# A change to a kernel

A Trainium2 kernel in Tile. Each change is traced through the code before it is run; then its result is given, and at the end why.

## The inputs

From the reference program:

~~~python
D_MODEL = 2048
BATCH = 1
SEQ = 256
DEPTH = 2
CHUNK = 64
N_MIXERS = 4
EPS = 1e-6
N_MOD = 6
CONV_WIDTH = 31
GLA_HEADS = 4
GLA_DK = D_MODEL // (2 * GLA_HEADS)
GLA_DV = D_MODEL // GLA_HEADS
GLA_GATE_RANK = 16
GLA_GATE_TEMP = 16.0
RET_HEADS = 8
RET_DK = D_MODEL // RET_HEADS
RET_DV = 2 * RET_DK
ROPE_BASE = 10000.0
SGU_CHUNK = 128
SGU_HEADS = 8
SGU_WIDTH = 2 * D_MODEL
SGU_HEAD_DIM = SGU_WIDTH // SGU_HEADS
FFN_HIDDEN = 5632
FFN_CONV_WIDTH = 3
GLA_IN = 2 * GLA_HEADS * GLA_DK + 2 * GLA_HEADS * GLA_DV + GLA_GATE_RANK
RET_IN = 2 * RET_HEADS * RET_DK + 2 * RET_HEADS * RET_DV
kernel_name = 'hybrid_streaming_encoder_interleaved'
_drawn_inputs = setup_inputs
def setup_inputs(seed: int = 0) -> dict:
    key = jax.random.key(seed)
    ks = iter(jax.random.split(key, 32))
    f32 = jnp.float32
    def nrm(shape, scale):
        return jax.random.normal(next(ks), shape, f32) * scale
    D, F = D_MODEL, FFN_HIDDEN
    nA, nB, nC, nD = (_n_uses(m) for m in range(N_MIXERS))
    return {
        'x': nrm((BATCH, SEQ, D), 1.0),
        'c': nrm((BATCH, D), 1.0),
        'ada_w': nrm((DEPTH, D, N_MOD * D), 0.5 * D ** -0.5),
        'ada_b': nrm((DEPTH, N_MOD * D), 0.02),
        'norm_g': 1.0 + nrm((DEPTH, 4, D), 0.05),
        'ffn_w_in': nrm((DEPTH, D, 2 * F), D ** -0.5),
        'ffn_conv_w': nrm((DEPTH, FFN_CONV_WIDTH, F), FFN_CONV_WIDTH ** -0.5),
        'ffn_conv_b': nrm((DEPTH, F), 0.02),
        'ffn_w_out': nrm((DEPTH, F, D), F ** -0.5),
        'cm_w_in': nrm((nA, D, 2 * D), D ** -0.5),
        'cm_dw_w': nrm((nA, CONV_WIDTH, D), CONV_WIDTH ** -0.5),
        'cm_dw_b': nrm((nA, D), 0.02),
        'cm_ln_g': 1.0 + nrm((nA, D), 0.05),
        'cm_ln_b': nrm((nA, D), 0.05),
        'cm_w_out': nrm((nA, D, D), D ** -0.5),
        'gla_w_in': nrm((nB, D, GLA_IN), D ** -0.5),
        'gla_w_gate': nrm((nB, GLA_GATE_RANK, GLA_HEADS * GLA_DK), GLA_GATE_RANK ** -0.5),
        'gla_b_gate': nrm((nB, GLA_HEADS * GLA_DK), 0.1),
        'gla_norm_g': 1.0 + nrm((nB, GLA_DV), 0.05),
        'gla_w_out': nrm((nB, GLA_HEADS * GLA_DV, D), (GLA_HEADS * GLA_DV) ** -0.5),
        'ret_w_in': nrm((nC, D, RET_IN), D ** -0.5),
        'ret_w_out': nrm((nC, RET_HEADS * RET_DV, D), (RET_HEADS * RET_DV) ** -0.5),
        'sgu_w_in': nrm((nD, D, 2 * SGU_WIDTH), D ** -0.5),
        'sgu_ln_g': 1.0 + nrm((nD, SGU_WIDTH), 0.05),
        'sgu_ln_b': nrm((nD, SGU_WIDTH), 0.05),
        'sgu_w_s': nrm((nD, SGU_HEADS, SGU_CHUNK, SGU_CHUNK), SGU_CHUNK ** -0.5),
        'sgu_b_s': 1.0 + nrm((nD, SGU_HEADS, SGU_CHUNK), 0.1),
        'sgu_w_out': nrm((nD, SGU_WIDTH, D), SGU_WIDTH ** -0.5),
    }
def setup_inputs(seed=0):
    import zlib
    import numpy as np
    out = dict(_drawn_inputs(seed))
    spreads = {}
    factors = {'ffn_conv_b': 7.492,
     'cm_dw_b': 3.849,
     'cm_ln_g': 2.767,
     'cm_ln_b': 2.882,
     'gla_b_gate': 4.272,
     'gla_norm_g': 4.15}
    for name, (base, spread) in spreads.items():
        noise = np.random.default_rng([zlib.crc32(name.encode()), seed]).standard_normal(out[name].shape)
        drawn = base * np.exp(spread * noise) if base else spread * noise
        out[name] = __import__('jax').numpy.asarray(drawn.astype(out[name].dtype))
    for name, factor in factors.items():
        out[name] = (out[name] * factor).astype(out[name].dtype)
    return out
~~~

## The kernel

This version passes the check below. Parts that the changes do not touch are left out, as marked.

~~~python
from contextlib import ExitStack
import concourse.bass as bass
import concourse.tile as tile
from concourse import mybir
from concourse._compat import with_exitstack
F32 = mybir.dt.float32
F32R = mybir.dt.float32r
BF16 = mybir.dt.bfloat16
AF = mybir.ActivationFunctionType
ALU = mybir.AluOpType
P = 128
D = 2048
KT = D // P
T = 256
FH = 5632
NF = FH // P
CW = 31
FW = 3
CH = 64
# ... lines 20 to 30 stand in the diff
        "qk0 v0 decays0 factors0 "
        "qk1 v1 decays1 scores0 factors1 "
        "qk2 outputs0 v2 gate00 gate10 norm0 decays2 gated0 scores1 factors2 "
        "qk3 outputs1 v3 gate01 gate11 norm1 decays3 gated1 scores2 factors3 "
# ... lines 35 to 42 stand in the diff
C_DWB = C_AB + 2 * 6 * KT
C_LNG = C_DWB + KT
C_LNB = C_LNG + KT
C_FW = C_LNB + KT
C_FB = C_FW + 2 * FW * NF
C_BG = C_FB + 2 * NF
C_GN = C_BG + 8
NPAR = C_GN + 4
class Stream:
    def __init__(self, tc, ctx, items, ada_row, ada_col, raw_bufs=4, split_bufs=4):
# ... lines 53 to 57 left out
        self.raw = ctx.enter_context(tc.tile_pool(name="raw", bufs=raw_bufs))
        self.parts = ctx.enter_context(tc.tile_pool(name="parts", bufs=split_bufs))
        self.cols = None
        self.ahead = raw_bufs
        self.loaded = 0
        self.done = 0
        self.pos = 0
        self.raws = {}
        self.tiles = {}
        self.late = []
        self.spare = {}
        self.sums = []
        self.hold = None
        self.first = SPLIT_FIRST
        self.index = {it["key"]: i for i, it in enumerate(items)}
    def load(self, upto):
        while self.loaded < min(upto, len(self.items)):
            it = self.items[self.loaded]
            pool = self.cols if it["early"] else self.raw
# ... lines 77 to 80 left out
    def _process(self, i):
# ... lines 82 to 84 left out
        r = self.raws.pop(i)
        if it["kind"] != "w":
            self.late.append((it, r))
# ... lines 88 to 90 left out
        for s in range(0, it["n"], w):
            if it["key"] in self.spare:
                pool, tag = self.spare[it["key"]][:2]
                hi, lo = (pool.tile([P, w], F32R, tag=tag, name=f"{a}{i}_{s}") for a in ("hi", "lo"))
            else:
                hi = self.parts.tile([P, w], F32R, tag="hi", name=f"hi{i}_{s}")
                lo = self.parts.tile([P, w], F32R, tag="lo", name=f"lo{i}_{s}")
            with self.tc.high_priority(self.first):
                a, v = self.hold[0 if s == 0 else 1] if self.hold else (None, None)
                with self.tc.issue_after(a.ins) if a else ExitStack():
                    nc.scalar.copy(hi[:, :w], r[:, s : s + w])
                with self.tc.issue_after(v.ins) if v else ExitStack():
# ... lines 103 to 105 left out
        self.tiles[i] = (his, los, w)
# ... lines 107 to 131 left out
        for _ in range(n):
# ... lines 133 to 144 left out
class Later(list):
    def __init__(self, make):
        self.make = make
    def need(self, k):
        while len(self) <= min(k, KT - 1):
            self.extend(self.make(len(self)))
@with_exitstack
def trunk_kernel(ctx: ExitStack, tc: tile.TileContext, x, cvec, ccol, adar, adac, adah, par, taps, wgate,
                 cin, cout, gin, gv, gout, fin, fout, out):
    nc = tc.nc
    V, A, G = nc.vector, nc.scalar, nc.gpsimd
    PS = bass.MemoryType.PSUM
    const = ctx.enter_context(tc.tile_pool(name="const", bufs=1))
    hpool = ctx.enter_context(tc.tile_pool(name="hpool", bufs=16))
    ypool = ctx.enter_context(tc.tile_pool(name="ypool", bufs=8))
    dram = ctx.enter_context(tc.tile_pool(name="dram", bufs=2, space=bass.MemoryType.DRAM))
    small = ctx.enter_context(tc.tile_pool(name="small", bufs=2))
    psum1 = ctx.enter_context(tc.tile_pool(name="psum1", bufs=1, space=PS))
# ... lines 163 to 165 left out
    A.dma_start(out=pr[:, :C_DWB], in_=par[:, :C_DWB])
    ones = const.tile([P, P], F32, tag="ones", name="ones")
    G.memset(ones, 1.0)
    epsb = const.tile([P, 1], F32, tag="epsb", name="epsb")
    G.memset(epsb, EPS)
    onec = const.tile([P, 1], F32, tag="onec", name="onec")
    G.memset(onec, 1.0)
    cz = const.tile([P, KT, 32], F32, tag="cz", name="cz")
    G.memset(cz, 0.0)
    table = const.tile([P, 1], F32, tag="table", name="table")
    A.activation(table, onec, AF.Silu)
    A.activation(cz[:, :, 0], cc, AF.Silu)
    cb = const.tile([P, D], F32, tag="cb", name="cb")
    ident = const.tile([P, P], F32, tag="ident", name="ident")
    G.memset(ident, 1.0)
    G.affine_select(out=ident, in_=ident, pattern=[[-1, P]], compare_op=ALU.is_equal, fill=0.0, base=0, channel_multiplier=1)
    mask32 = const.tile([P, 32], F32, tag="mask32", name="mask32")
    V.tensor_add(mask32, ident[:, :32], ident[:, 32:64])
    V.tensor_add(mask32, mask32, ident[:, 64:96])
    V.tensor_add(mask32, mask32, ident[:, 96:])
    X = [[const.tile([P, 512], F32, tag=f"x{t}{c}", name=f"x{t}{c}") for c in range(4)] for t in range(2)]
    mod = {(l, m): const.tile([P, KT], F32, tag=f"m{l}{m}", name=f"m{l}{m}") for l in range(2) for m in range(6)}
    def pc(c, n=1):
        return pr[:, c : c + n]
    items = []
    def item(kind, key, src, n=D):
        early = key[0] == "col" or key[:2] == ("row", 0) and key[2] != 5
        items.append(dict(kind=kind, key=key, src=src, n=n, early=early))
    def wblk(key, src, n=2048):
        item("w", key, src, n)
    rows, cols = [], []
    def fill(n):
        for l, m, k in rows[:n]:
            item("row", ("row", l, m, k), adar[l, m * KT + k])
        del rows[:n]
    def fillc(n):
        for l, m, k, nk, i in cols[:n]:
            item("col", ("col", l, m, k, nk, i), adac[m, k // 4, i] if nk == 4 else adah[1 - m, k // 2, i])
        del cols[:n]
    def ada_step(s):
# ... lines 206 to 212 stand in the diff
        if kind == "col":
            cols.insert(0, (0, m, k0, nk, i))
            fillc(1)
# ... lines 216 to 223 stand in the diff
    n = 0
    for s, (k0, nk, j0, j1) in enumerate(STEPS):
        for i in range((j1 - j0) * nk // 8):
            wblk(("cin", s, i), cin[n])
            n += 1
            for a in range(ADA[s][i]):
                if ada and (s < 2 or s == 3 or s == 2 and a == 0):
                    put(ada.pop(0))
                else:
                    fill(1)
    assert not ada
    gap_cols = list(cols[:4])
    fillc(4)
# ... lines 237 to 244 stand in the diff
    def ffn_items(l):
        for g, (p0, np_) in enumerate(GROUPS):
            for j in range(p0, p0 + np_):
                wblk(("fa", l, j), fin[l, j])
                wblk(("fb", l, j), fin[l, NF + j])
                fill(j > 2)
            for c in range(4):
                for i in range(np_ // 4):
                    wblk(("fo", l, g, c, i), fout[l, p0 // 4 + i, c])
                    fill(g < len(GROUPS) - 1 or c < 3)
    rows += [(0, 5, k) for k in range(KT)]
    rows += [(1, m, k) for k in range(KT) for m in (1, 0)]
    rows += [(1, m, k) for m in (2, 3) for k in range(KT)]
    ffn_items(0)
    rows += [(1, 4, k) for k in range(KT)]
# ... lines 260 to 282 left out
    assert not rows
    rows += [(1, 5, k) for k in range(KT)]
    ffn_items(1)
    assert not rows
    def ada_row(key, r):
        _, l, m, k = key
        with tc.issue_after(apool["ln"].ins) if "ln" in apool and l == 0 else ExitStack():
            V.tensor_tensor_reduce(out=r, in0=r, in1=cb, scale=1.0, scalar=0.0, op0=ALU.mult, op1=ALU.add,
                                   accum_out=mod[l, m][:, k : k + 1])
    def ada_col(key, r):
        _, l, m, k0, nk, i = key
        n = nk * P
        if i == 0:
            apool["t"] = psum1.tile([P, 512], F32, tag="ada", name=f"ada{l}{m}{k0}")[:, :n]
        ps = apool["t"]
        per = D // n
        for j in range(per):
            kt = per * i + j
            with tc.issue_after(apool["tok"].ins) if "tok" in apool else ExitStack():
                nc.tensor.matmul(ps[32 * (j % 4) : 32 * (j % 4) + 32], cz[:, kt], r[:, j * n : (j + 1) * n],
                                 start=kt < 4, stop=kt >= KT - 4, tile_position=(0, 32 * (j % 4)))
        if i == KT // per - 1:
# ... lines 305 to 318 stand in the diff
    apool = {}
    st = Stream(tc, ctx, items, ada_row, ada_col)
    early = ExitStack()
    st.cols = early.enter_context(tc.tile_pool(name="cols", bufs=4))
    for t in range(2):
        st.load(t + 2)
        for c in range(4):
            nc.sync.dma_start(out=X[t][c], in_=x[t, :, c * 512 : (c + 1) * 512])
    st.load(5)
    nc.sync.dma_start(out=cb, in_=cvec.to_broadcast([P, D]))
    nc.sync.dma_start(out=pr[:, C_DWB:], in_=par[:, C_DWB:])
    pp = {"ps": ctx.enter_context(tc.tile_pool(name="psum", bufs=6, space=PS))}
    def mm_blocks(keys, act, nk=KT):
        parts = [st.get(key, 1 if key is keys[-1] else 0) for key in keys]
        pss = [pp["ps"].tile([P, 2 * T], F32, tag="ps", name="ps_" + "_".join(map(str, key))) for key in keys]
        run = 2 if isinstance(act, Later) and len(act) < nk else RUN
        for k0 in range(0, nk, run):
            if isinstance(act, Later):
                act.need(k0 + run + 2)
            for ps, (hi, lo) in zip(pss, parts):
                for k in range(k0, k0 + run):
                    nc.tensor.matmul(ps, hi(k * P), act[k], start=k == 0, stop=False)
                for k in range(k0, k0 + run):
                    nc.tensor.matmul(ps[:, :T], lo(k * P), act[k][:, :T], start=False, stop=k == nk - 1)
        return pss
    def mm_block(key, act, nk=KT):
        return mm_blocks([key], act, nk)[0]
    def evac(ps, dst):
        t = small.tile([P, T], F32, tag="t", name="t", bufs=3)[: ps.shape[0]]
        A.copy(t, ps[:, T:])
        V.tensor_add(dst, ps[:, :T], t)
    def split(src, dst):
        A.copy(dst[:, :T], src)
        V.tensor_sub(dst[:, T:], src, dst[:, :T].bitcast(F32))
    def token_squares(src, ss, t, c):
        junk = small.tile([P, 512], BF16, tag="sq", name="junk", bufs=3)
        return A.activation(junk, src, AF.Square, accum_out=ss[t][:, c : c + 1])
    def new_sums(name):
        return [small.tile([P, 4], F32, tag=f"ss{t}", name=f"ss{name}{t}") for t in range(2)]
    def token_rstd(ss, name):
        r = small.tile([P, 1], F32, tag="tr", name="tr" + name)
        V.tensor_reduce(r, ss, mybir.AxisListType.X, ALU.add)
        A.activation(r, r, AF.Sqrt, bias=epsb, scale=1.0 / D)
        V.reciprocal(r, r)
        return r
    def warm(func, src):
        d = small.tile([P, 1], F32, tag="warm", name="warm")
        A.activation(d, src[:, :1], func, scale=0.0, bias=onec)
    def rstd_of(acc, n, name):
        r = small.tile([P, T], F32, tag="rstd", name=name, bufs=1)
        A.activation(r, acc, AF.Sqrt, bias=epsb, scale=1.0 / n)
        V.reciprocal(r, r)
        return r
    def add_bias(l, m):
        ks = [k for k in range(KT) if ("row", l, m, k) in st.index]
        a, n = ks[0], len(ks)
        for k in range(0, KT, 4):
            if k not in ks:
                st.upto(("col", l, m, k, 4, 3))
        st.upto(("row", l, m, a + n - 1))
        V.tensor_add(mod[l, m][:, a : a + n], mod[l, m][:, a : a + n], pc(C_AB + l * 96 + m * KT + a, n))
    def scale_gain(l, which, sc, a=0, n=KT):
        g = pc(C_NG + l * 64 + which * KT + a, n)
        V.scalar_tensor_tensor(mod[l, sc][:, a : a + n], mod[l, sc][:, a : a + n], 1.0, g, ALU.add, ALU.mult)
    def token_diag(ss, name):
        r = token_rstd(ss, name)
        dg = small.tile([P, P], F32, tag="dgx", name="dgx" + name, bufs=2)
        apool["dg"] = V.tensor_scalar_mul(dg, ident, r)
        return dg
    def h_tiles(l, which, sh, sc, dg, ks):
        hs = []
        for k0 in ks[::2]:
            ps = pp["ps"].tile([P, 2, T], F32, tag="ps", name=f"ps_h{l}{which}_{k0}")
            for k in (k0, k0 + 1):
                for t in range(2):
                    nc.tensor.matmul(ps[:, k - k0, t * P : (t + 1) * P], X[t][k // 4][:, (k % 4) * P : (k % 4 + 1) * P],
                                     dg[t], start=True, stop=True)
            for k in (k0, k0 + 1):
                n = ps[:, k - k0]
# ... lines 398 to 408 stand in the diff
    def pre_norm(l, which, sh, sc, dg):
        add_bias(l, sh)
        add_bias(l, sc)
        scale_gain(l, which, sc)
        st.prepare(1, 0)
        st.hold = (None, apool["x"]), (apool["sq"], apool["dg"])
        st.prepare(2, 0)
        st.hold = None
        return Later(lambda k: h_tiles(l, which, sh, sc, dg, range(k, k + 2)))
    def gate_rows(l, which, gate, room=None):
        add_bias(l, gate)
        V.tensor_mul(mod[l, gate], mod[l, gate], pc(C_NG + l * 64 + which * KT, KT))
        row = dram.tile([KT, P], F32, tag="row", name=f"row{l}{which}")
        with nc.allow_non_contiguous_dma("2048 numbers"):
            G.dma_start(out=row.rearrange("k p -> p k"), in_=mod[l, gate])
        gs = []
        for c in range(4):
            g = room[c].rearrange("p (a b) -> p a b", b=P) if room else hpool.tile([P, 4, P], F32, tag="h", name=f"g{l}{which}{c}")
            G.dma_start(out=g, in_=row[4 * c : 4 * c + 4].unsqueeze(0).to_broadcast([P, 4, P]))
            gs.append(g.rearrange("p a b -> p (a b)"))
        return gs
    def token_products(pv, t, parts, act, kt, nk):
# ... lines 431 to 434 left out
        nc.tensor.matmul(pv, ah, wh, start=kt == 0, stop=False)
        nc.tensor.matmul(pv, ah, wl, start=False, stop=False)
        apool["tok"] = nc.tensor.matmul(pv, al, wh, start=False, stop=kt == nk - 1)
    def mm_tokens(key, act, nk, each, last=False):
        pv = [pp["ps"].tile([P, 512], F32, tag="ps", name="ps_" + "_".join(map(str, key)) + f"_{t}") for t in range(2)]
        if last:
            n = nk // 4
            parts = [st.get(key + (i,), 0 if i == n - 1 else 1) for i in range(n)]
            for t in range(2):
                for kt in range(nk):
                    token_products(pv[t], t, parts[kt // 4], act, kt, nk)
                each(t, pv[t])
            return
        for i in range(nk // 4):
            parts = st.get(key + (i,), 1)
            for kk in range(4):
                for t in range(2):
                    token_products(pv[t], t, parts, act, 4 * i + kk, nk)
        for t in range(2):
            each(t, pv[t])
    def keep_clock(src, tag="ada"):
        pool = psum1 if tag == "ada" else pp["ps"]
        ps = pool.tile([P, 512], F32, tag=tag, name="clock")
        nc.tensor.matmul(ps[:, : src.shape[-1]], ident, src, start=True, stop=True)
    def post_norm(l, which, t, ss, ys, last=False):
        if t and not last:
            for c in range(2):
                keep_clock(ys[t, c])
# ... lines 463 to 476 stand in the diff
        ss = new_sums(f"y{l}{which}")
        ys, dg, gs = {}, {}, []
        for c in range(4):
            def each(t, pv):
# ... lines 481 to 488 stand in the diff
                if c == 3:
                    dg[t] = post_norm(l, which, t, ss, ys)
            mm_tokens((name, c), act, KT, each, c == 3)
        return dg
    def conv_mixer(l):
# ... lines 494 to 500 stand in the diff
                    token_squares(X[t][c], ss, t, c)
            dg = [token_diag(ss[t], f"in{t}") for t in range(2)]
# ... lines 503 to 542 stand in the diff
                    Y[j] = pool.tile([P, 2, T], F32, tag=tag, name=f"pair{j}")
                    A.copy(Y[j], ps)
                    return
                V.tensor_add(Y[j], Y[j], ps)
# ... lines 547 to 574 stand in the diff
            A.activation(cb, cb, AF.Silu)
# ... lines 576 to 582 stand in the diff
                        st.flush()
                        st.finish()
                        after = step_tiles(s + 1)
                    for j in range(j0 + per * i, j0 + per * i + per):
                        ps = pp["ps"].tile([P, 2, T], F32, tag="ps", name=f"ps_cin{s}_{j}")
                        for b in range(2):
                            for k in range(nk):
                                o = ((j % per * 2 + b) * nk + k) * P
                                ah, al = hs[k][:, :T], hs[k][:, T:]
                                nc.tensor.matmul(ps[:, b], hi(o), ah, start=k == 0, stop=False)
                                nc.tensor.matmul(ps[:, b], hi(o), al, start=False, stop=False)
# ... lines 594 to 612 stand in the diff
            r = small.tile([P, T], F32, tag="rstd", name="r_ln", bufs=1)
            us = []
            line = []
            def queue(f, *args):
                with tc.issue_after(line[-1].ins) if line else ExitStack():
                    line.append(f(*args))
            def center(j):
                if j < KT:
                    queue(V.tensor_sub, zs[j], zs[j], mu)
            def low(j):
                if j >= 0:
                    queue(V.tensor_sub, us[j][:, T:], zs[j], us[j][:, :T].bitcast(F32))
            with tc.high_priority(SPLIT_FIRST):
                queue(V.scalar_tensor_tensor, part_a, acc["m"], 1.0 / D, part_a, ALU.mult, ALU.add)
                queue(V.tensor_add, mu, mean_a, part_a)
                A.activation(part_a, part_a, AF.Square)
                queue(V.scalar_tensor_tensor, r, acc["v"], 1.0 / D, part_a, ALU.mult, ALU.subtract)
                queue(V.tensor_scalar_max, r, r, 0.0)
                A.activation(r, r, AF.Sqrt, bias=epsb)
                warm(AF.Silu, r)
# ... lines 633 to 638 stand in the diff
                    us.append(hpool.tile([P, 2 * T], F32R, tag="h", name=f"uc{j}"))
                    A.copy(us[j][:, :T], zs[j])
                    low(j - 2)
                    center(j + 3)
                low(KT - 2)
# ... lines 644 to 650 stand in the diff
            st.ahead = 4
        pp["u"] = ctx.enter_context(tc.tile_pool(name="upool", bufs=16))
        return dg
    def ffn(l, dg, last):
        hs = pre_norm(l, 2, 3, 4, dg)
        ss = new_sums(f"y{l}3")
        ys, dg = {}, {}
        with tc.tile_pool(name="ff", bufs=2) as ff:
            for g, (p0, np_) in enumerate(GROUPS):
                us = []
                for j in range(p0, p0 + np_):
# ... lines 662 to 669 left out
                    A.activation(cv, a, AF.Identity, bias=pc(C_FB + l * NF + j), scale=pc(c0 + 2))
                    V.scalar_tensor_tensor(cv[:, 1:], a[:, : T - 1], pc(c0 + 1), cv[:, 1:], ALU.mult, ALU.add)
                    V.scalar_tensor_tensor(cv[:, 2:], a[:, : T - 2], pc(c0), cv[:, 2:], ALU.mult, ALU.add)
                    A.activation(cv, cv, AF.Silu)
# ... lines 674 to 678 left out
                    u = pp["u"].tile([P, 2 * T], F32R, tag="u", name=f"u{l}_{j}")
                    split(b, u)
                    us.append(u)
                if g == len(GROUPS) - 1:
                    gs = gate_rows(l, 3, 5)
                    st.spare["fo", l, g, 3, 1] = hpool, "h", 512
                for c in range(4):
                    def each(t, pv):
                        if g == 0:
                            ys[t, c] = ypool.tile([P, 512], F32, tag="y", name=f"yf{l}_{t}{c}")
                            A.copy(ys[t, c], pv)
                            return
                        V.tensor_add(ys[t, c], ys[t, c], pv)
                        if g == len(GROUPS) - 1:
# ... lines 693 to 699 stand in the diff
                    mm_tokens(("fo", l, g, c), us, np_, each, end)
        return dg
    def gla_mixer(l, dg):
        hs = pre_norm(l, 0, 0, 1, dg)
        with tc.tile_pool(name="gl", bufs=1) as gl:
            mask = gl.tile([P, P], F32, tag="mask", name="mask")
            G.memset(mask, 1.0)
            G.affine_select(out=mask, in_=mask, pattern=[[-1, P]], compare_op=ALU.is_gt, fill=0.0, base=0, channel_multiplier=1)
            G.memset(mask[CH:, :CH], 0.0)
            ps, q00 = mm_blocks([("g",), ("q", 0, 0)], hs)
# ... lines 710 to 712 left out
            q, k, v, r, of, squares, us = {}, {}, {}, {}, {}, {}, []
            def queries_keys(h):
                qt = ypool.tile([P, 2 * T], F32, tag="y", name=f"q{h}")
                kt = ypool.tile([P, 2 * T], F32, tag="y", name=f"k{h}")
                for b in range(2):
                    ps = q00 if h == b == 0 else mm_block(("q", h, b), hs)
                    q[h, b] = qt[:, b * T : (b + 1) * T]
                    t = small.tile([P, T], F32, tag="t", name="t", bufs=3)
                    A.activation(t, ps[:, T:], AF.Copy, scale=1.0 / 16)
                    V.scalar_tensor_tensor(q[h, b], ps[:, :T], 1.0 / 16, t, ALU.mult, ALU.add)
# ... lines 723 to 726 left out
            def values(h):
                def each(t, pv):
                    v[h, t] = ypool.tile([P, 512], F32, tag="y", name=f"v{h}{t}")
                    A.copy(v[h, t], pv)
                mm_tokens(("v", h), hs, KT, each)
            def after(key):
                return tc.issue_after(apool[key].ins) if key in apool else ExitStack()
            def decays(h):
                gw = free[:16, T:]
                nc.sync.dma_start(out=gw, in_=wgate[:, h * T : (h + 1) * T])
                zs, es, bls = [], [], []
                for b in range(2):
                    n = f"{h}{b}"
                    ps = pp["ps"].tile([P, 2 * T], F32, tag="ps", name="pz" + n)
                    nc.tensor.matmul(ps[:, :T], gw[:, b * P : (b + 1) * P], glow, start=True, stop=True)
                    z = gl.tile([P, T], F32, tag=f"z{b}", name="z" + n, bufs=2)
                    A.activation(z, ps[:, :T], AF.Identity, bias=pc(C_BG + 2 * h + b))
                    e = gl.tile([P, T], F32, tag=f"ep{b}", name="ep" + n, bufs=2)
                    V.scalar_tensor_tensor(e, z, -1.0, z, ALU.mult, ALU.min)
                    zs.append(z)
                    es.append(e)
                with after("silu"):
                    for e in es:
                        A.activation(e, e, AF.Exp)
                    for e in es:
                        apool["exp"] = A.activation(e, e, AF.Ln, bias=onec)
                for b in range(2):
                    z, e = zs[b], es[b]
                    V.scalar_tensor_tensor(z, z, 0.0, e, ALU.min, ALU.subtract)
                    for c in range(0, T, CH):
                        V.tensor_tensor_scan(z[:, c : c + CH], ones[:, :CH], z[:, c : c + CH], 0.0, ALU.mult, ALU.add)
                    bl = gl.tile([P, 4], F32, tag=f"bl{b}", name=f"bl{h}{b}", bufs=2)
# ... lines 759 to 768 left out
                    ex = small.tile([P, T], F32, tag="sq", name="ex" + n, bufs=3)
# ... lines 770 to 791 left out
                pf = pp["ps"].tile([P, 512], F32, tag="ps", name=f"pf{h}")
                pb = pp["ps"].tile([P, 512], F32, tag="ps", name=f"pb{h}")
# ... lines 794 to 809 left out
                S = gl.tile([P, T + P], F32, tag="S", name=f"S{h}")
# ... lines 811 to 816 left out
            def outputs(h, S):
                for i in range(4):
                    o = i * P
                    po = pp["ps"].tile([P, 512], F32, tag="ps", name=f"po{h}{i}")
# ... lines 821 to 825 left out
                    sq = small.tile([P, T], F32, tag="sq", name=f"sqo{h}{i}", bufs=3)
# ... lines 827 to 832 left out
            def norm(h):
                acc = psum1.tile([P, T], F32, tag="acc", name=f"acco{h}")
# ... lines 835 to 844 left out
            def gated(h, i):
                V.tensor_mul(r[h, i], r[h, i], of[h, i])
                u = pp["u"].tile([P, 2 * T], F32R, tag="u", name=f"o{h}{i}")
                split(r[h, i], u)
                us.append(u)
            parts = {}
            for step, h in GLA_ORDER:
                if step == "qk":
                    queries_keys(h)
                elif step == "v":
                    values(h)
                elif step == "decays":
                    parts[h] = decays(h)
                elif step == "factors":
                    parts[h] = factors(h, *parts[h])
                elif step == "scores":
                    parts[h] = scores(h, *parts[h])
                elif step == "outputs":
                    outputs(h, parts.pop(h))
                elif step == "norm":
                    norm(h)
                elif step == "gate0":
                    gate(h, 0)
                elif step == "gate1":
# ... lines 869 to 875 left out
        with tc.tile_pool(name="go", bufs=8) as go:
            st.spare["gout", 3, 1] = hpool, "h", 512
            st.spare["gout", 3, 2] = go, "go", 512
# ... lines 879 to 883 left out
_DRAM = [
    ("x", (2, P, D)), ("cvec", (1, D)), ("ccol", (P, KT)),
    ("adar", (2, 96, P, D)), ("adac", (6, 4, 4, P, D)), ("adah", (2, 2, 2, P, D)), ("par", (P, NPAR)), ("taps", (P, KT * 32)), ("wgate", (16, 1024)),
    ("cin", (32, P, D)), ("cout", (4, 4, P, D)), ("gin", (33, P, D)), ("gv", (4, 4, P, D)), ("gout", (4, 4, P, D)),
    ("fin", (2, 2 * NF, P, D)), ("fout", (2, FH // 512, 4, P, D)),
]
def program():
    import concourse.bacc as _bacc
    nc = _bacc.Bacc("TRN2", target_bir_lowering=False, num_devices=1)
    args = [nc.dram_tensor(f"in_{n}", s, F32, kind="ExternalInput").ap() for n, s in _DRAM]
    args.append(nc.dram_tensor("out_0_dram", (2, P, D), F32, kind="ExternalOutput").ap())
    with tile.TileContext(nc) as tc:
        trunk_kernel(tc, *args)
    return nc
def layout(inp):
    import numpy as np
    g = {k: np.asarray(v) for k, v in inp.items() if not k.startswith(("ret_", "sgu_"))}
    def cols(a):
        return a.reshape(-1, P).T
    def blocks(w):
        k, n = w.shape
        return w.reshape(k // P, P, n // P, P).transpose(2, 1, 0, 3).reshape(n // P, P, k)
# ... lines 906 to 913 stand in the diff
        fw, cols(g["ffn_conv_b"]), cols(g["gla_b_gate"]), cols(g["gla_norm_g"]),
    ], axis=1)
    gw = g["gla_w_in"][0]
    ci = blocks(g["cm_w_in"][0])
    ci = np.stack([ci[:KT], ci[KT:]], axis=1).reshape(KT, 2, P, KT, P)
    ci = [ci[j0:j1, :, :, k0 : k0 + nk].reshape(-1, 8 // nk, 2, P, nk, P).transpose(0, 3, 1, 2, 4, 5).reshape(-1, P, D)
          for k0, nk, j0, j1 in STEPS]
    ah = g["ada_w"][0].reshape(2, 8, P, 6, 8, T)[:, :, :, 1::-1, :2].transpose(3, 4, 0, 2, 1, 5)
    wr = np.concatenate([gw[:, :2048], gw[:, 4096:6160], np.zeros((D, 112), gw.dtype)], axis=1)
    res = dict(
        x=g["x"].reshape(2, P, D), cvec=g["c"], ccol=g["c"].reshape(KT, P).T,
        adar=g["ada_w"].transpose(0, 2, 1).reshape(2, 96, P, D),
        adac=g["ada_w"][0].reshape(4, 4, P, 6, 4, 512).transpose(3, 4, 0, 2, 1, 5).reshape(6, 4, 4, P, D), adah=ah, par=par, taps=late, wgate=g["gla_w_gate"][0],
        cin=np.concatenate(ci), cout=tokblocks(g["cm_w_out"][0]), gin=blocks(wr), gv=tokblocks(gw[:, 2048:4096]), gout=tokblocks(g["gla_w_out"][0]),
        fin=np.stack([blocks(w) for w in g["ffn_w_in"]]), fout=np.stack([tokblocks(w) for w in g["ffn_w_out"]]),
    )
    return {f"in_{n}": np.ascontiguousarray(res[n]).reshape(s) for n, s in _DRAM}
def kernel(**inputs):
    import numpy as np
# ... lines 933 to 935 left out
    return np.asarray(r.results[0]["out_0_dram"]).reshape(1, T, D)
~~~

## The check

Each version is built for the chip and then run in the instruction-level simulator with its race detector on. The run must end, and the outputs must be finite and agree with the reference within bounds. A version can fail by a data race, a semaphore race, a deadlock, NaN or inf, wrong values, a read of memory that it has not written, or a refusal by the build. The simulator fills memory that was never written with NaN and refuses most reads of bytes that still belong to an earlier tile. Tile gives a tile its slot at its first write; tiles of one tag take their slots in the order in which the code first writes them, while other ready work may be reordered; a deadlock over slots is found when the kernel is built.

## Change 1, to the kernel above

~~~diff
--- before.py
+++ after.py
@@ -20,11 +20,11 @@
 EPS = 1e-6
 SPLIT_FIRST = 200
 RUN = 8
-LAG = 2
-NA = 10
+LAG = 1
+NA = 12
 STEPS = ((0, 2, 0, 16), (2, 2, 0, 16), (4, 4, 0, 16), (8, 4, 0, 8), (12, 4, 0, 8), (8, 8, 8, 16))
-ADA = ((2, 1, 1, 0), (3, 3, 2, 0), (1, 1, 2, 1, 2, 1, 2, 1), (3, 3, 2, 0), (2, 3, 3, 2), (2, 2, 2, 2, 2, 1, 1, 0))
-COLS = {2: (0, 4), 4: (8, 16)}
+ADA = ((2, 1, 1, 0), (3, 3, 2, 0), (1, 1, 2, 1, 2, 1, 2, 1), (3, 3, 2, 0), (3, 3, 3, 3), (2,) * 8)
+COLS = {4: (12, 16)}
 GLA_ORDER = [
     (w[:-1], int(w[-1]))
     for w in (
@@ -35,8 +35,7 @@
         "gate02 outputs2 gate12 norm2 gated2 scores3 gate03 outputs3 gate13 norm3 gated3"
     ).split()
 ]
-COLS_COUT = (0, 0, 0, 0), (1, 1, 1, 1), (1, 1, 1, 1), (0, 0, 0, 0)
-ROWS_COUT = (0, 0, 0, 1), (1, 1, 2, 1), (2, 1, 1, 1), (0, 0, 0, 0)
+ROWS_COUT = (1, 1, 1, 1), (1, 1, 1, 1), (1, 2, 1, 1), (0, 0, 0, 0)
 GROUPS = ((0, 16), (16, 16), (32, 12))
 C_NG = 0
 C_AB = C_NG + 2 * 4 * KT
@@ -206,7 +205,7 @@
         nk = STEPS[s][1]
         if nk == 2:
             return [(s, "col", m, i) for m in (1, 0) for i in range(2)]
-        return [e for i in range(4) for e in ((s, "col", 1, i), (s, "row", 0, i))]
+        return [e for i in range(4) for e in ((s, "col" if s == 2 else "row", 1, i), (s, "row", 0, i))]
     def put(e):
         s, kind, m, i = e
         k0, nk = STEPS[s][:2]
@@ -216,8 +215,8 @@
         else:
             rows.insert(0, (0, m, k0 + i))
             fill(1)
-    cols += [(0, m, k, 4, i) for m in (2, 4) for k in range(*COLS[m], 4) for i in range(4)]
-    rows += [(0, m, k) for m in (2, 3, 4) for k in range(KT) if m == 3 or not COLS[m][0] <= k < COLS[m][1]]
+    cols += [(0, m, k, 4, i) for m in COLS for k in range(*COLS[m], 4) for i in range(4)]
+    rows += [(0, m, k) for m in (2, 3, 4) for k in range(KT) if m not in COLS or not COLS[m][0] <= k < COLS[m][1]]
     for e in ada_step(0):
         put(e)
     ada = [e for s in range(1, 5) for e in ada_step(s)]
@@ -237,8 +236,6 @@
     for c in range(4):
         for i in range(4):
             wblk(("cout", c, i), cout[i, c])
-            n = COLS_COUT[c][i]
-            fillc(n)
             fill(ROWS_COUT[c][i])
     assert not cols
     assert not rows
@@ -305,14 +302,16 @@
             trs = []
             for h in range(0, n, T):
                 tr = small.tile([P, T], F32, tag="sq", name=f"adat{l}{m}{k0}{h}", bufs=3)
-                V.transpose(out=tr, in_=ps[:, h : h + T])
+                with tc.issue_after(apool["r"].ins) if "r" in apool else ExitStack(), tc.high_priority(SPLIT_FIRST):
+                    V.transpose(out=tr, in_=ps[:, h : h + T])
                 trs.append(tr.rearrange("p (c a i) -> p c a i", a=4, i=32))
             def sums():
                 pt = apool["sums"](f"adas{l}{m}{k0}")
                 for c, tr in enumerate(trs):
                     for a in range(4):
-                        nc.tensor.matmul(pt[32 * a : 32 * a + 32, 2 * c : 2 * c + 2], mask32, tr[:, :, a, 0],
-                                         start=True, stop=True, tile_position=(0, 32 * a))
+                        with tc.issue_after(apool["tok"].ins) if "tok" in apool else ExitStack():
+                            nc.tensor.matmul(pt[32 * a : 32 * a + 32, 2 * c : 2 * c + 2], mask32, tr[:, :, a, 0],
+                                             start=True, stop=True, tile_position=(0, 32 * a))
                 with tc.high_priority(SPLIT_FIRST):
                     V.tensor_add(mod[l, m][:, k0 : k0 + nk], pt[:, :nk], pc(C_AB + l * 96 + m * KT + k0, nk))
             st.sums.append(sums)
@@ -398,11 +397,8 @@
                 h = hpool.tile([P, 2 * T], F32R, tag="h", name=f"h{l}{which}_{k}")
                 f = small.tile([P, T], F32, tag="t", name="hn", bufs=3)
                 a1, s1 = mod[l, sc][:, k : k + 1], mod[l, sh][:, k : k + 1]
-                A.activation(h[:, :T], n, AF.Identity, bias=s1, scale=a1)
-                if k % 2:
-                    A.activation(f, n, AF.Identity, bias=s1, scale=a1)
-                else:
-                    V.tensor_scalar(f, n, a1, s1, ALU.mult, ALU.add)
+                A.activation(f, n, AF.Identity, bias=s1, scale=a1)
+                V.tensor_copy(h[:, :T], f)
                 V.tensor_sub(h[:, T:], f, h[:, :T].bitcast(F32))
                 hs.append(h)
         return hs
@@ -463,14 +459,14 @@
         r = token_rstd(ss[t], f"y{l}{which}{t}")
         sx = new_sums(f"x{l}{which}{t}")
         if t and not last:
-            keep_clock(ys[t, 3])
+            keep_clock(ys[t, 2])
         for c in range(4):
             apool["x"] = V.scalar_tensor_tensor(X[t][c], ys[t, c], r, X[t][c], ALU.mult, ALU.add)
             if last:
                 nc.sync.dma_start(out=out[t, :, c * 512 : (c + 1) * 512], in_=X[t][c])
             else:
                 token_squares(X[t][c], sx, t, c)
-                if t:
+                if t and c < 3:
                     keep_clock(X[t][c])
         return None if last else token_diag(sx[t], f"x{l}{which}{t}")
     def proj_out(name, act, l, which, gate, room=None):
@@ -481,8 +477,11 @@
                 if not gs:
                     gs.extend(gate_rows(l, which, gate, room))
                 y = ypool.tile([P, 512], F32, tag="y", name=f"y{l}{which}_{t}{c}")
+                if c == 3:
+                    apool["sq"] = token_squares(pv, ss, t, c)
                 V.tensor_mul(y, pv, gs[c])
-                apool["sq"] = token_squares(pv, ss, t, c)
+                if c < 3:
+                    apool["sq"] = token_squares(pv, ss, t, c)
                 ys[t, c] = y
                 if c == 0 and t == 1:
                     warm(AF.Sqrt, y)
@@ -494,7 +493,7 @@
         with early as cx:
             st.ahead = 8
             cm = cx.enter_context(tc.tile_pool(name="cm", bufs=2))
-            tp = cm.tile([P, KT, 4, 8], F32, tag="tp", name="tp", bufs=1)
+            tp = cm.tile([P, KT, 32], F32, tag="tp", name="tp", bufs=1)
             ss = new_sums("in")
             for t in range(2):
                 for c in range(4):
@@ -503,40 +502,66 @@
             hs = []
             Y, zs = {}, {}
             on_pe = []
-            zrs = [cm.tile([P, 4, 28 + T], F32, tag=f"zr{i}", name=f"zr{i}", bufs=1) for i in range(3)]
-            for zr in zrs:
-                G.memset(zr, 0.0)
+            zps = [cm.tile([P, 32 + T], F32, tag=f"zp{i}", name=f"zp{i}", bufs=1) for i in range(3)]
+            for zp in zps:
+                G.memset(zp[:, :32], 0.0)
             def step_tiles(s):
                 k0, nk = STEPS[s][:2]
-                if nk == 4:
-                    V.tensor_add(mod[l, 0][:, k0 : k0 + nk], mod[l, 0][:, k0 : k0 + nk], pc(C_AB + l * 96 + k0, nk))
+                for m in range(2):
+                    if ("row", l, m, k0) in st.index:
+                        V.tensor_add(mod[l, m][:, k0 : k0 + nk], mod[l, m][:, k0 : k0 + nk], pc(C_AB + l * 96 + m * KT + k0, nk))
                 scale_gain(l, 0, 1, k0, nk)
                 return h_tiles(l, 0, 0, 1, dg, range(k0, k0 + nk))
             added, squared, done = [], [], []
             mean_a = cm.tile([P, T], F32, tag="mean", name="mean_a", bufs=1)
             part_a = cm.tile([P, T], F32, tag="part", name="part_a", bufs=1)
-            def squares(j):
+            acc = {}
+            def squares(js):
                 n = len(squared)
                 if n == 0:
+                    acc["q"] = psum1.tile([P, T], F32, tag="acc", name="acc_q")
+                elif n == NA:
+                    qa = cm.tile([P, T], F32, tag="sq0", name="qa", bufs=1)
+                    A.activation(qa, acc["q"], AF.Copy, scale=1.0 / 32)
                     acc["v"] = psum1.tile([P, T], F32, tag="acc", name="acc_v")
-                sq = small.tile([P, T], F32, tag="sq", name=f"sq{j}", bufs=3)
-                V.tensor_sub(sq, zs[j], mean_a)
-                A.activation(sq, sq, AF.Square)
-                nc.tensor.matmul(acc["v"], ones, sq, start=n == 0, stop=n == KT - 1)
-                squared.append(j)
-            acc = {}
-            def mean_add(j):
+                    nc.tensor.matmul(acc["v"], ones, qa, start=True, stop=False)
+                sqs = []
+                for i, j in enumerate(js):
+                    sq = cm.tile([P, T], F32, tag=f"sq{i}", name=f"sq{j}", bufs=1)
+                    V.tensor_sub(sq, zs[j], mean_a)
+                    A.activation(sq, sq, AF.Square)
+                    sqs.append(sq)
+                sums("q", "v", n, sqs)
+                squared.extend(js)
+            def sums(few, all_, n, tiles):
+                for i, z in enumerate(tiles):
+                    if n < NA:
+                        nc.tensor.matmul(acc[few][32 * i : 32 * i + 32], ones[:, :32], z, start=n == 0, stop=n == NA - 4,
+                                         tile_position=(0, 32 * i))
+                    else:
+                        nc.tensor.matmul(acc[all_], ones, z, start=all_ == "m" and n == NA, stop=n == KT - 1)
+            def mean_add():
                 n = len(added)
-                if n in (0, NA):
-                    acc["m"] = (psum1 if n == 0 else pp["ps"]).tile([P, 2 * T], F32, tag="acc" if n == 0 else "ps", name=f"acc_m{n}")[:, :T]
-                nc.tensor.matmul(acc["m"], ones, zs[j], start=n in (0, NA), stop=n in (NA - 1, KT - 1))
-                added.append(j)
-                if n == NA - 1:
-                    A.activation(mean_a, acc["m"], AF.Copy, scale=1.0 / (NA * P))
+                js = done[: 4 if n < NA else 1]
+                if n < NA and len(js) < 4 or not js:
+                    return
+                del done[: len(js)]
+                if n == 0:
+                    acc["p"] = psum1.tile([P, T], F32, tag="acc", name="acc_p")
+                elif n == NA:
+                    acc["m"] = pp["ps"].tile([P, 2 * T], F32, tag="ps", name="acc_m")[:, :T]
+                sums("p", "m", n, [zs[j] for j in js])
+                added.extend(js)
+                if n + 4 == NA:
+                    A.activation(part_a, acc["p"], AF.Copy, scale=1.0 / 32)
+                    pm = pp["ps"].tile([P, 2 * T], F32, tag="ps", name="acc_a")[:, :T]
+                    nc.tensor.matmul(pm, ones, part_a, start=True, stop=True)
+                    A.activation(mean_a, pm, AF.Copy, scale=1.0 / (NA * P))
                     V.tensor_scalar_mul(part_a, mean_a, NA / KT - 1.0)
-                if n >= NA - 1:
-                    for i in added[len(squared) :][: 3 if n < KT - 1 else KT]:
-                        squares(i)
+            def square_add():
+                n = len(squared)
+                if len(added) >= NA and n < len(added):
+                    squares(added[n : n + (4 if n < NA else 1)])
             def gather(j, ps, last):
                 if j not in Y:
                     pool, tag = (hpool, "h") if j < 8 else (ypool, "y")
@@ -547,28 +572,42 @@
                 if last:
                     g = small.tile([P, T], F32, tag="t", name="g", bufs=3)
                     A.activation(g, Y[j][:, 1], AF.Sigmoid)
-                    zs[j] = z = Y[j][:, 1]
-                    zp = Y[j][:, 0]
-                    V.tensor_mul(zp, zp, g)
-                    zr = zrs[j % 3]
-                    zd = dram.tile([4, 32, T], F32, tag="zd", name=f"zd{j}", bufs=3)
-                    G.dma_start(out=zd.rearrange("b n t -> (b n) t"), in_=zp)
-                    for i in range(4):
-                        G.dma_start(out=zr[32 * i : 32 * i + 32, :, 28 + i :], in_=zd.rearrange("b n t -> n b t")[:, :, : T - i])
+                    zs[j] = Y[j][:, 1]
+                    V.tensor_mul(zps[j % 3][:, 32:], Y[j][:, 0], g)
                     on_pe.append(j)
+            def conv_taps(j):
+                pss = [pp["ps"].tile([P, 2 * T], F32, tag="ps", name=f"ps_taps{j}_{b}")[:, :T] for b in range(4)]
+                for h in range(2):
+                    zt = cm.tile([P, 16, 32], F32, tag="zt", name="zt", bufs=2)
+                    V.tensor_mul(zt, tp[:, j, 16 * h : 16 * h + 16].unsqueeze(2).to_broadcast([P, 16, 32]),
+                                 mask32.unsqueeze(1).to_broadcast([P, 16, 32]))
+                    for d in range(16 * h, min(16 * h + 16, CW)):
+                        c = d % 4
+                        for b in range(4):
+                            nc.tensor.matmul(pss[b][32 * c : 32 * c + 32], zt[32 * b : 32 * b + 32, d % 16],
+                                             zps[j % 3][32 * b : 32 * b + 32, 32 - d : 32 - d + T],
+                                             start=d < 4, stop=d + 4 >= CW, tile_position=(32 * b, 32 * c))
+                zc = cm.tile([P, 4, T], F32, tag="zc", name="zc")
+                for b in range(4):
+                    A.copy(zc[:, b], pss[b])
+                return zc
+            def conv_sum(j, zc):
+                ps = pp["ps"].tile([P, 2 * T], F32, tag="ps", name=f"ps_conv{j}")[:, :T]
+                for b in range(4):
+                    nc.tensor.matmul(ps[32 * b : 32 * b + 32], mask32, zc[:, b], start=True, stop=True, tile_position=(0, 32 * b))
+                A.activation(zs[j], ps, AF.Identity, bias=pc(C_DWB + j))
+            summing = []
             def conv():
-                j = on_pe.pop(0)
-                ps = pp["ps"].tile([P, 2 * T], F32, tag="ps", name=f"ps_conv{j}")[:, :T]
-                for a in range(8):
-                    if a % 4 == 0:
-                        zt = cm.tile([P, 4, 4, 32], F32, tag="zt", name="zt", bufs=2)
-                        V.tensor_mul(zt, tp[:, j, :, a : a + 4].rearrange("p b a -> p a b").unsqueeze(3).to_broadcast([P, 4, 4, 32]),
-                                     mask32.unsqueeze(1).unsqueeze(1).to_broadcast([P, 4, 4, 32]))
-                    for b in range(4):
-                        nc.tensor.matmul(ps[32 * b : 32 * b + 32], zt[:, a % 4, b], zrs[j % 3][:, b, 28 - 4 * a : 28 - 4 * a + T],
-                                         start=a == 0, stop=a == 7, tile_position=(0, 32 * b))
-                A.activation(zs[j], ps, AF.Identity, bias=pc(C_DWB + j))
-                return j
+                old = summing[:]
+                summing.clear()
+                if on_pe:
+                    j = on_pe.pop(0)
+                    summing.append((j, conv_taps(j)))
+                for j, zc in old:
+                    conv_sum(j, zc)
+                mean_add()
+                square_add()
+                done.extend(j for j, _ in old)
             apool["sums"] = lambda name: psum1.tile([P, 2 * T], F32, tag="acc", name=name)
             st.upto(("col", l, 0, 0, 2, 1))
             hs = step_tiles(0)
@@ -576,7 +615,7 @@
             for s, (k0, nk, j0, j1) in enumerate(STEPS):
                 per, end = 8 // nk, (j1 - j0) * nk // 8 - 1
                 if s == 2:
-                    nc.sync.dma_start(out=tp.rearrange("p j b a -> p (j b a)"), in_=taps)
+                    nc.sync.dma_start(out=tp.rearrange("p j d -> p (j d)"), in_=taps)
                 for i in range(end + 1):
                     hi, lo = st.get(("cin", s, i))
                     if s < 4 and i == end:
@@ -594,19 +633,15 @@
                                 nc.tensor.matmul(ps[:, b], lo(o), ah, start=False, stop=k == nk - 1)
                         gather(j, ps, k0 + nk == KT)
                         if len(on_pe) > LAG:
-                            z = conv()
-                            for i in done:
-                                mean_add(i)
-                            done[:] = [z]
+                            conv()
                 hs, before = (before + hs if s == 4 else after), hs
             apool["sums"] = lambda name: pp["ps"].tile([P, 2 * T], F32, tag="ps", name=name)
             st.prepare(2)
-            while on_pe:
-                z = conv()
-                for i in done:
-                    mean_add(i)
-                done[:] = [z]
-            mean_add(*done)
+            while on_pe or summing:
+                conv()
+            while len(squared) < KT:
+                mean_add()
+                square_add()
             zs = [zs[j] for j in range(KT)]
             warm(AF.Sqrt, mean_a)
             mu = cm.tile([P, T], F32, tag="mu", name="mu", bufs=1)
@@ -633,6 +668,7 @@
                 for j in range(3):
                     center(j)
                 queue(V.reciprocal, r, r)
+                apool["r"] = line[-1]
                 for j in range(KT):
                     queue(V.tensor_mul, zs[j], zs[j], r)
                     A.activation(zs[j], zs[j], AF.Silu, bias=pc(C_LNB + j), scale=pc(C_LNG + j))
@@ -644,7 +680,8 @@
                 low(KT - 1)
                 apool["ln"] = line[-1]
             st.upto(("col",) + gap_cols[-1], False)
-            room = [zr.rearrange("p a b -> p (a b)")[:, a * 512 : (a + 1) * 512] for zr in zrs[:2] for a in range(2)]
+            room = [cm.tile([P, 4, T], F32, tag="zc", name=f"gs{i}") for i in range(2)]
+            room = [r.rearrange("p a b -> p (a b)")[:, a * 512 : (a + 1) * 512] for r in room for a in range(2)]
             for i in (1, 2):
                 st.spare["cout", 3, i] = st.cols, "raw", D
             dg = proj_out("cout", us, l, 1, 2, room)
@@ -693,7 +730,9 @@
                             apool["sq"] = token_squares(ys[t, c], ss, t, c)
                             if c == 0 and t == 1:
                                 warm(AF.Sqrt, ys[1, c])
-                            V.tensor_mul(ys[t, c], ys[t, c], gs[c])
+                            y = pv if c == 3 else ys[t, c]
+                            V.tensor_mul(y, ys[t, c], gs[c])
+                            ys[t, c] = y
                             if c == 3:
                                 dg[t] = post_norm(l, 3, t, ss, ys, last)
                     end = g == len(GROUPS) - 1 and c == 3
@@ -906,8 +945,7 @@
     def tokblocks(w):
         return w.reshape(-1, 4, P, 4, 512).transpose(0, 3, 2, 1, 4).reshape(-1, 4, P, D)
     dw = g["cm_dw_w"][0]
-    late = np.concatenate([dw[::-1], np.zeros((32 - CW, D), dw.dtype)]).reshape(8, 4, KT, 4, 32)
-    late = late.transpose(1, 4, 2, 3, 0).reshape(P, KT * 32)
+    late = np.concatenate([dw[::-1], np.zeros((32 - CW, D), dw.dtype)]).reshape(32, KT, P).transpose(2, 1, 0).reshape(P, KT * 32)
     fw = g["ffn_conv_w"].reshape(2, FW, NF, P).transpose(3, 0, 2, 1).reshape(P, 2 * NF * FW)
     par = np.concatenate([
         cols(g["norm_g"]), cols(g["ada_b"]), cols(g["cm_dw_b"]), cols(g["cm_ln_g"]), cols(g["cm_ln_b"]),
~~~

### Trace

1. The hunks in order.
- Constants: LAG 1, NA 12, new ADA rows 4 and 5, COLS only {4: (12,16)}, new ROWS_COUT, COLS_COUT removed.
- `ada_step`: steps 3 and 4 take m=1 as "row" items.
- `cols`/`rows` lists follow COLS.
- cout loop: `fillc` removed.
- `ada_col`: order edges on "r" and "tok"; PSUM tag "ada".
- `h_tiles`: `f` by ScalarE, hi half of `h` by `V.tensor_copy`.
- `post_norm`: `keep_clock` sources moved.
- `proj_out`: squares before the multiply for c==3; both read `pv`.
- conv mixer: `tp` [P,16,32]; `zps` [P,288]; tags sq0..sq3, zt, zc; psum1 tag "acc" (bufs 1), tag "ps" (bufs 6); 16-tile tap matmuls; new mean and variance sums.
- `room` taken from tag "zc".
- `ffn`: for c==3 the gated result goes into `pv` (PSUM).
- `layout`: taps as [p, j, d].

2. Do the item counts meet the asserts? Steps 1 to 4 give 4+8+8+8 = 28 ada entries. Puts: s=0 4, s=1 8, s=2 8 (a==0 of each i), s=3 8; total 28, so `assert not ada` holds. Rows list: 16 (m=2) + 16 (m=3) + 12 (m=4) = 44. Fills: s=2 gives 11−8 = 3, s=4 12, s=5 16, ROWS_COUT 4+4+5 = 13; total 44. `cols` holds 4 items and `fillc(4)` empties it.

3. Are the entries in the stream before `step_tiles`? Step 3 needs entries 13 to 20. After s=1, 12 are placed; s=2 places one per i, the last behind ("cin",2,7). `step_tiles(3)` runs after `st.get(("cin",2,7))`, `st.flush()`, `st.finish()`. The old ADA row 2 is unchanged, and the last entry is (3,"row",0,3) in both versions. The m=1 rows come earlier. `step_tiles` adds the bias for m=1 only when the row key exists: k0=8, 12. For k0=4 m=1 is a col, whose `sums` adds the bias. For k0=0, 2 both are cols. No bias is doubled. `add_bias(0,4)`: ks=0..11, k=12 goes to ("col",0,4,12,4,3), which exists. `add_bias(0,2)`: all 16 rows.

4. Tap arithmetic. `late[d] = dw[30−d]`, so `tp[p,j,d]` weights delay d of channel j·128+p. `zt[p,d,i] = tp·mask32[p,i]` is a diagonal per 32-block. The matmul (d,b) contracts partitions 32b..32b+31 and writes `pss[b][32c+i]`, rhs columns 32−d..32−d+256, inside 288 for d=0..30. Columns 0..31 are memset to zero. `start=d < 4` opens each quadrant c once. Last d per c: 28, 29, 30, 27; each has d+4 ≥ 31, and d=26 gives 30, not a stop. `conv_sum` sums over c through `mask32` into channel 32b+i. Correct.

5. Bank conflicts? The Trainium skill, "PSUM — Partial Sum Buffer", says different row tiles must not write one bank at once, while column tiles may, and groups in different quadrants are independent. Each row tile b has its own tile `pss[b]`, and c selects the quadrant. All 128 partitions of each `pss[b]` are written before `A.copy(zc[:, b], pss[b])`.

6. `zps[j % 3]` reuse: with LAG 1, `conv_taps(j)` is traced right after `gather(j+1)`, well before `gather(j+3)` rewrites. Tag "zc" has bufs 2: zc(j) is written while zc(j−1) waits for `conv_sum` in the same call; two live. Tag "ps": `pss` 4 plus ps_cin or ps_conv; each is released by ScalarE or VectorE reads that need no further "ps" slot. With `acc_m` held, 1+4+1 = 6 fits.

7. Schedule. Last gathers come in order 0..7 (s=4), 8..15 (s=5). Call n does taps n−1, sum n−2, and `done` gains it after `mean_add`. Calls 1..15 run in the loop, 16 and 17 after. Groups of four go at calls 6, 10, 14 (n=0,4,8): `start=n == 0`, `stop=n == 8`. Call 14 makes `mean_a`, then squares n=0. Call 15: mean j=12 (opens `acc_m`), squares n=4. Call 16: j=13, squares n=8. Call 17: j=14, squares n=12. The tail loop adds j=15 with stop, then squares 13, 14, 15.

8. Values. `acc_p` partition block i holds the sum over tiles i, i+4, i+8; the ones matmul over 128 partitions counts each 32 times, cancelled by 1/32. `mean_a` = sum/(12·128). `part_a` is then overwritten with −0.25·`mean_a`, and acc_m/D + part_a = mu − mean_a. `acc_v` is seeded with start=True from `qa`, then four adds with start False. Variance = v/D − (mu−mean_a)². Consistent.

9. Tag "acc", one slot: the early `adas` tiles end by s=2, since step 3 and 4 have no cols. Then acc_p, released by the copy to `part_a`; acc_q, released by the copy to `qa`; acc_v. Tag sq0, one slot: `qa` is read by the seed matmul before sq(12) takes the slot. No cycle.

10. Order edges. "r" is set after the reciprocal; the gap col transpose is traced at `st.upto(gap_cols[-1], False)` or earlier, an edge to an earlier instruction. When `sums` runs is in left-out lines. `room` uses both "zc" slots after the last `conv_sum`.

11. `h_tiles`: `V.tensor_copy` into an F32R tile from fp32, then the remainder against the bitcast. VectorE already writes F32R in `h[:, T:]`; lo is computed from the stored hi. The Trainium skill does not say more.

12. `ffn`, last group, c==3: `V.tensor_add(ys, ys, pv)`, squares read the SBUF sum, then `V.tensor_mul(pv, ys, gs)` writes fp32 to PSUM, legal, both inputs in SBUF. `post_norm` reads `ys[t,3]` in `scalar_tensor_tensor`, one PSUM tensor input. The Trainium skill, "SBUF — State Buffer", says TensorE cannot read PSUM, so `keep_clock(ys[t, 3])` would be illegal; it became `ys[t, 2]`, and the loop uses c in 0..1. `pv[t]` is released after that read; two slots of six.

13. SBUF of pool `cm`: removed zr 3×4544 = 13632 B; added zp 3×1152, zc 2×4096, sq 4×1024 = 15744 B; zt stays 2×2048. Growth is about 2.1 KiB; the total cannot be formed from the printed lines.

14. Weighing. Counts, indices, accumulation flags and slots all close. The riskiest new access is the 16-tile tap matmul, closed by one `pss[b]` per row tile and `start=d < 4`. Remaining exposure is the 2.1 KiB of SBUF growth and slot order under the new edges. The forecast is a pass.

Verdict before the run: it passes the check (chance of passing: 66 in 100).

### Result

The version passed the check. It also gave the right result on a Trainium2 chip.

## Why change 1 passed

A near version failed with a data race:

~~~text
PsumBankConflict: PSUM bank conflict (core 0): PE WRITE(ps_taps0_0_1921) and the earlier PE WRITE(ps_taps0_0_1921) both use PSUM bank 6, partitions 0-31, and nothing orders them: the earlier instruction is PE instruction #1145 and engine PE is only synchronized with PE instructions through #1120. PSUM collision: two Tensor Engine matmuls from different row tiles (stationary operands at SBUF partitions 0 and 32, tiling mode 32x32) write the same PSUM bank quadrant (partitions 0-31 and 0-31) without ordering. The PE array runs different row tiles of one tiling mode concurrently; on trn2 this is NRT error 1004 (PSUM_COLLISION) at 4 or more fp32 columns per matmul and silently wrong sums at 1-2  [cut]
~~~

From that version to this one:

~~~diff
--- before.py
+++ after.py
@@ -577,19 +577,18 @@
                     on_pe.append(j)
             def conv_taps(j):
-                pss = [pp["ps"].tile([P, 2, T], F32, tag="ps", name=f"ps_taps{j}_{b}") for b in range(2)]
+                pss = [pp["ps"].tile([P, 2 * T], F32, tag="ps", name=f"ps_taps{j}_{b}")[:, :T] for b in range(4)]
                 for h in range(2):
                     zt = cm.tile([P, 16, 32], F32, tag="zt", name="zt", bufs=2)
                     V.tensor_mul(zt, tp[:, j, 16 * h : 16 * h + 16].unsqueeze(2).to_broadcast([P, 16, 32]),
                                  mask32.unsqueeze(1).to_broadcast([P, 16, 32]))
-                    for a in range(4 * h, 4 * h + 4):
-                        for b in (0, 2, 1, 3):
-                            for c in range(min(4, CW - 4 * a)):
-                                d = 4 * a + c
-                                nc.tensor.matmul(pss[b // 2][32 * c : 32 * c + 32, b % 2], zt[32 * b : 32 * b + 32, d % 16],
-                                                 zps[j % 3][32 * b : 32 * b + 32, 32 - d : 32 - d + T],
-                                                 start=a == 0 and b % 2 == 0, stop=d + 4 >= CW, tile_position=(32 * b, 32 * c))
+                    for d in range(16 * h, min(16 * h + 16, CW)):
+                        c = d % 4
+                        for b in range(4):
+                            nc.tensor.matmul(pss[b][32 * c : 32 * c + 32], zt[32 * b : 32 * b + 32, d % 16],
+                                             zps[j % 3][32 * b : 32 * b + 32, 32 - d : 32 - d + T],
+                                             start=d < 4, stop=d + 4 >= CW, tile_position=(32 * b, 32 * c))
                 zc = cm.tile([P, 4, T], F32, tag="zc", name="zc")
-                for b in range(2):
-                    A.copy(zc[:, 2 * b : 2 * b + 2], pss[b])
+                for b in range(4):
+                    A.copy(zc[:, b], pss[b])
                 return zc
             def conv_sum(j, zc):
~~~

The most exposed new code is the tap convolution in `conv_taps`. It issues 32×32 matmuls at `tile_position=(32 * b, 32 * c)`, so four row tiles b run on the array.

The rule comes from the Trainium skill, "PSUM — Partial Sum Buffer": different row tiles must not access one PSUM bank at the same time, and software has to keep them apart. Column tiles may share a bank on disjoint partitions. The message states the row-tile half of this rule.

The near version made two `[P, 2, T]` tiles. Each is 512 fp32 = 2 KiB, one bank. It wrote `pss[b // 2][32 * c : 32 * c + 32, b % 2]`, so b=0 and b=1 shared `ps_taps0_0`, differing only in columns. The message names this pair: both writes to `ps_taps0_0_1921`, bank 6, partitions 0-31 (c=0), stationary operands at SBUF partitions 0 and 32. The issue order `(0, 2, 1, 3)` gave them no ordering.

The passing version allocates `[P, 2 * T]` tiles `for b in range(4)`, a whole bank each, and writes `pss[b][32 * c : 32 * c + 32]`. A bank now sees one row tile only. `start=d < 4` opens each quadrant c once, and the last taps d = 28, 29, 30, 27 carry `stop`. The chip run gave the right result.

The trace in hindsight. Step 5 decided it: one `pss[b]` bank per row tile, with c selecting the quadrant. The near version's message confirms that this was the live risk. Step 3 (entries placed before `step_tiles(3)`), step 10 (when `sums` runs) and step 13 (SBUF total) rested partly on left-out lines. The result settles the open doubts: the 2112 B growth of pool `cm` fits, the new order edges leave no slot deadlock, the six "ps" slots suffice, and the `V.tensor_copy` into an F32R tile builds and gives right values.

To carry over. When a change packs matmuls with different row positions in `tile_position`, check that no two row tiles of one tiling mode write the same PSUM bank quadrant without ordering. Disjoint columns of one bank, or an interleaved issue order, do not separate them.
